# A change to a kernel

A Trainium2 kernel in raw Bass. Each change is traced through the code before it is run; then its result is given, and at the end why.

## The inputs

From the reference program:

~~~python
D_MODEL = 1024
BATCH = 1
SEQ = 1024
DEPTH = 1
DEC_BATCH = 8
DEC_SEQ = 8
PAST_LEN = 1024
PAGE_SIZE = 128
M_HEADS = 4
M_DQK = 128
M_DV = D_MODEL // M_HEADS
M_CHUNK = 64
A_HEADS = 16
A_KV = 4
A_HD = D_MODEL // A_HEADS
A_GROUP = A_HEADS // A_KV
WINDOW = 128
WIN_CACHE = min(WINDOW, PAST_LEN)
D_FF = 4 * D_MODEL
EPS = 1e-6
F_BIAS = 3.0
_SIZES = (M_HEADS * M_DQK, M_HEADS * M_DQK, M_HEADS * M_DV, M_HEADS * M_DV, M_HEADS, M_HEADS,
          A_HEADS * A_HD, A_KV * A_HD, A_KV * A_HD, D_MODEL, D_MODEL)
D_IN = 2 * M_HEADS * M_DQK + 2 * M_HEADS * M_DV + 2 * M_HEADS + A_HEADS * A_HD + 2 * A_KV * A_HD + 2 * D_MODEL
kernel_name = 'hybrid_mlstm_swa_sink_decoder_step'
_drawn_inputs = setup_inputs
def setup_inputs(seed: int = 0) -> dict:
    key = jax.random.key(seed)
    ks = jax.random.split(key, 20)
    nrm = lambda k, shape, scale: jax.random.normal(k, shape, jnp.float32) * scale
    b_i = nrm(ks[9], (DEPTH, M_HEADS), 0.1)
    b_f = F_BIAS + nrm(ks[10], (DEPTH, M_HEADS), 0.5)
    return {
        'x_prompt': nrm(ks[0], (BATCH, SEQ, D_MODEL), 1.0),
        'x_sample': nrm(ks[1], (DEC_BATCH, DEC_SEQ, D_MODEL), 1.0),
        'state_C': nrm(ks[2], (DEPTH, DEC_BATCH, M_HEADS, M_DQK, M_DV), 0.3),
        'state_n': nrm(ks[3], (DEPTH, DEC_BATCH, M_HEADS, M_DQK), 1.0),
        'state_m': jax.random.uniform(ks[4], (DEPTH, DEC_BATCH, M_HEADS), jnp.float32, -1.0, 1.0),
        'cache_k': nrm(ks[5], (DEPTH, DEC_BATCH, WIN_CACHE, A_KV, A_HD), 1.0),
        'cache_v': nrm(ks[6], (DEPTH, DEC_BATCH, WIN_CACHE, A_KV, A_HD), 1.0),
        'norm_attn': 1.0 + nrm(ks[7], (DEPTH, D_MODEL), 0.02),
        'w_in': nrm(ks[8], (DEPTH, D_MODEL, D_IN), D_MODEL ** -0.5),
        'b_gate': jnp.concatenate([b_i, b_f], axis=-1),
        'mlstm_norm': 1.0 + nrm(ks[11], (DEPTH, M_HEADS * M_DV), 0.02),
        'sinks': nrm(ks[12], (DEPTH, A_HEADS), 0.5),
        'w_out': nrm(ks[13], (DEPTH, D_MODEL, D_MODEL), D_MODEL ** -0.5),
        'norm_mlp': 1.0 + nrm(ks[14], (DEPTH, D_MODEL), 0.02),
        'w_up': nrm(ks[15], (DEPTH, D_MODEL, D_FF), D_MODEL ** -0.5),
        'w_down': nrm(ks[16], (DEPTH, D_FF, D_MODEL), D_FF ** -0.5),
        'norm_final': 1.0 + nrm(ks[17], (D_MODEL,), 0.02),
    }
def setup_inputs(seed=0):
    import zlib
    import numpy as np
    out = dict(_drawn_inputs(seed))
    spreads = {}
    factors = {'mlstm_norm': 21.572, 'sinks': 200.0, 'norm_mlp': 9.047, 'norm_final': 23.528}
    for name, (base, spread) in spreads.items():
        noise = np.random.default_rng([zlib.crc32(name.encode()), seed]).standard_normal(out[name].shape)
        drawn = base * np.exp(spread * noise) if base else spread * noise
        out[name] = __import__('jax').numpy.asarray(drawn.astype(out[name].dtype))
    for name, factor in factors.items():
        out[name] = (out[name] * factor).astype(out[name].dtype)
    return out
~~~

## The kernel

This version passes the check below. Parts that the changes do not touch are left out, as marked.

~~~python
from contextlib import ExitStack
import concourse.bass as bass
from concourse import mybir
F32 = mybir.dt.float32
F32R = mybir.dt.float32r
ALU = mybir.AluOpType
ACT = mybir.ActivationFunctionType
P = 128
D = 1024
SEQ = 1024
NSEQ = 8
DSEQ = 8
T = SEQ + NSEQ * DSEQ
NT = (T + P - 1) // P
KT = D // P
MH = 4
DK = 128
DV = 256
VA = DV + 1
HD = 64
NKV = 4
GRP = 4
# ... lines 23 to 25 left out
BIG = 1e30
C_MQ, C_MK, C_MV, C_MO = 0, 512, 1024, 2048
C_GATE = 3072
C_AQ = 3080
C_AK = 4104
C_AV = 4360
C_GA = 4616
C_GB = 5640
WCOLS = 256
BLK = KT * (WCOLS + 8)
CHUNKS = [(0, 384), (384, 384), (768, 320)]
QK_SCALE = float(DK) ** -0.5
ATT_SCALE = float(HD) ** -0.5
NG = FF // WCOLS
# ... lines 40 to 49 stand in the diff
BLOCKS = block_list()
NPROJ = len(BLOCKS) - 4
NATURAL = ("v", "av", "out")
def n_units(b):
    return NT if BLOCKS[b][0] in NATURAL else 2 * len(CHUNKS)
# ... lines 55 to 57 left out
B_MLP = len(BLOCKS)
RING = 3
UP_UNITS = 2 * len(CHUNKS)
DN_UNITS = 2 * NT
def units_of(first, last):
    return [(b, u) for b in range(first, last + 1) for u in range(n_units(b))]
def spread(units, slots):
    n, out, at = sum(slots), [], 0
    for k in range(len(slots)):
        upto = -(-len(units) * sum(slots[:k + 1]) // n)
        out.append(units[at:upto])
# ... lines 69 to 75 stand in the diff
        for _u in range(n_units(_b)):
            GATES[_b, _u] = len(GATES)
def layer_kernel(nc, x_prompt, x_sample, state_C, state_n, state_m, cache_k, cache_v, norm_attn, w_in, b_gate,
                 mlstm_norm, sinks, w_out, norm_mlp, w_up, w_down, norm_final,
                 y_prompt, y_sample, p_C, p_n, p_m, p_k, p_v, s_C, s_n, s_m, s_k, s_v):
# ... lines 81 to 89 left out
    gate_rows = nc.dram_tensor("gate_rows", (2, MH, T), F32, kind="Internal").ap()
    ends_dram = nc.dram_tensor("ends_dram", (MH, 16), F32, kind="Internal").ap()
    mask_dram = nc.dram_tensor("mask_dram", (DSEQ, NSEQ * 192), F32, kind="Internal").ap()
    ctx = ExitStack()
    with ctx:
# ... lines 95 to 101 left out
        bank = [ctx.enter_context(nc.psum_tensor(f"bank{n}", [P, 512], F32)) for n in range(8)]
        ident = sb("ident", [P, P])
# ... lines 104 to 119 left out
        sig = sb("sig", [P, 2, 384])
# ... lines 121 to 126 left out
        with s:
# ... lines 128 to 141 left out
            with ExitStack() as s2:
                a2 = scope_alloc(s2)
# ... lines 144 to 147 left out
                kwz = a2("kwz", [64, NSEQ, P])
                hjunk = a2("hjunk", [P, DV])
                wgt = a2("wgt", [P, 2, 2, P])
                qs = a2("qs", [P, 2, 2, P])
                kw = a2("kw", [P, 2, 2, P])
            a2 = a
            row_i = a2("row_i", [MH, T])
            row_f = a2("row_f", [MH, T])
            row_t = a2("row_t", [MH, T])
            row_b = a2("row_b", [MH, T])
            row_m = a2("row_m", [MH, T])
            row_x = a2("row_x", [MH, T])
            row_r = a2("row_r", [MH, T])
            q4 = a2("q4", [P, T])
        vaug = (vaug0, vaug1)
# ... lines 163 to 176 stand in the diff
                smask = a2("smask", [P, NSEQ, 192])
                kc = a2("kc", [P, 2, NKV * HD])
                vc = a2("vc", [P, 2, NKV * HD])
                kcT = a2("kcT", [P, 2, 2, P])
                sprob = a2("sprob", [P, 2, 192])
                spT = a2("spT", [P, 2, P])
                o2 = a2("o2", [P, P])
                qsmp = a2("qsmp", [P, 2, NSEQ, GRP, DSEQ])
                sst = a2("sst", [P, 2, 6])
                kout = a2("kout", [P, 2, NKV * HD])
        with ExitStack() as s:
            a = scope_alloc(s)
            x2 = a("x2", [P, NT, D])
            hid_hi = a("hid_hi", [P, 2, 2, T], F32R)
            hid_lo = a("hid_lo", [P, 2, 2, T], F32R)
# ... lines 192 to 201 left out
        consts = sem("consts")
# ... lines 203 to 209 left out
        free_a = sem("free_a")
# ... lines 211 to 244 left out
        ml_t = sem("ml_t")
# ... lines 246 to 251 left out
        cin_out = sem("cin_out")
        pc_out = sem("pc_out")
# ... lines 254 to 258 left out
        at_p0 = sem("at_p0")
        at_p1 = sem("at_p1")
        at_v = sem("at_v")
        at_o = sem("at_o")
# ... lines 263 to 298 left out
        def mq(p, hh, at):
            return hT[:, p * GRP + hh, at]
        def mk(p, hh, at):
            return hT[:, p * GRP + 2 + hh, at]
        def half_view(n, rows):
            return bank[n][:, :].rearrange("p (k t) -> p k t", t=P)[:, :, 0:rows]
        RAW_DMAS = [{"aq": 4, "mo": 4, "ga": 4, "gb": 4, "out": 4}.get(x[0], 1) for x in BLOCKS]
# ... lines 306 to 308 left out
        def by_group(v):
            return v.rearrange("t (g c) -> t g c", g=GRP)
        def cols(i):
            return slice(i * P, i * P + rows_of(i))
        def done_before(b):
            if b < NPROJ:
                return gemm_a, FIRST_UNIT[b + 1]
# ... lines 316 to 322 stand in the diff
        def _(sp):
            def load_block(b):
                kind = BLOCKS[b][0]
                if b >= 2:
# ... lines 327 to 333 left out
                elif kind in ("v", "mk", "mq", "av", "ak"):
                    c0 = {"v": C_MV, "mk": C_MK, "mq": C_MQ, "av": C_AV, "ak": C_AK}[kind]
                    c0 += WCOLS * (BLOCKS[b][1] if len(BLOCKS[b]) > 1 else 0)
                    sp.dma_start(r, w_in_k[:, :, c0:c0 + WCOLS]).then_inc(raw_in[b % 2], 16)
                elif kind == "out":
                    cq = BLOCKS[b][1]
                    src = w_out[0].rearrange("(p h g c) n -> h p c g n", p=2, h=2, g=GRP)
                    for h in range(2):
                        for p in range(2):
                            sp.dma_start(r[64 * h:64 * h + 64, GRP * p:GRP * p + GRP, :],
                                         src[h, p, :, :, cq * WCOLS:(cq + 1) * WCOLS]).then_inc(raw_in[b % 2], 16)
                else:
                    c0 = {"aq": C_AQ, "mo": C_MO, "ga": C_GA, "gb": C_GB}[kind]
                    _, p, gg = BLOCKS[b]
                    for h in range(2):
                        for g in range(2):
                            at = c0 + (2 * p + h) * 256 + (2 * gg + g) * HD
                            sp.dma_start(r[:, :, (2 * g + h) * HD:(2 * g + h + 1) * HD],
                                         w_in_k[:, :, at:at + HD]).then_inc(raw_in[b % 2], 16)
            def small(dst, src):
                sp.dma_start(dst, src, allow_slow_non_contiguous=True).then_inc(const_in, 16)
# ... lines 355 to 403 left out
            def load_cin(n):
                p, hh, half = n // 4, n // 2 % 2, n % 2
                h = 2 * p + hh
                if n >= 2:
                    sp.wait_ge(cin_out, 32 * 4 * p if n % 4 < 2 else 32 * (n - 1))
                sp.dma_start(Cin[:, half, :, 0:DV],
                             state_C[0, 4 * half:4 * half + 4, h].rearrange("b k v -> k b v")).then_inc(cin_in[half], 16)
                sp.dma_start(Cin[:, half, :, DV:VA],
                             state_n[0, 4 * half:4 * half + 4, h].rearrange("b k -> k b").unsqueeze(2),
                             allow_slow_non_contiguous=True).then_inc(cin_in[half], 16)
            def store_cin(n):
                p, hh, half = n // 4, n // 2 % 2, n % 2
                h = 2 * p + hh
                sp.wait_ge(ml_sc, 4 * (n + 1))
                sp.dma_start(s_C[0, 4 * half:4 * half + 4, h].rearrange("b k v -> k b v"),
                             Cin[:, half, :, 0:DV]).then_inc(cin_out, 16)
                sp.dma_start(s_n[0, 4 * half:4 * half + 4, h].rearrange("b k -> k b").unsqueeze(2),
                             Cin[:, half, :, DV:VA], allow_slow_non_contiguous=True).then_inc(cin_out, 16)
# ... lines 422 to 425 left out
            def mlstm(p):
# ... lines 427 to 439 left out
                sp.dma_start(p_C[0, 0, 2 * p:2 * p + 2].rearrange("h k v -> k h v"),
                             Cst[:, :, 0:DV]).then_inc(pc_out, 16)
                sp.dma_start(p_n[0, 0, 2 * p:2 * p + 2].rearrange("h k -> k h").unsqueeze(2),
                             Cst[:, :, DV:VA], allow_slow_non_contiguous=True).then_inc(pc_out, 16)
# ... lines 444 to 446 left out
                fill(FILL_ML[p][2 * NT - 2])
                for n in range(4 * p + 2, 4 * p + 4):
                    store_cin(n)
                fill(FILL_ML[p][2 * NT - 1])
# ... lines 451 to 458 stand in the diff
                for n in range(16):
                    sp.dma_start(smask[n * DSEQ:(n + 1) * DSEQ, :, :].rearrange("t b c -> t (b c)"),
                                 mask_dram).then_inc(mask_io, 16)
                fill(FILL_ATT[32])
                for s in range(NSEQ):
# ... lines 464 to 468 left out
                    if s >= 1:
                        fill(FILL_ATT[33 + 2 * (s - 1)])
                        fill(FILL_ATT[34 + 2 * (s - 1)])
                fill(FILL_ATT[47])
                fill(FILL_ATT[48])
                sp.wait_ge(ko_e, 2)
                sp.dma_start(p_k[0, 0].rearrange("t h d -> t (h d)"), kout[:, 0, :]).then_inc(out_dma, 16)
                sp.dma_start(p_v[0, 0].rearrange("t h d -> t (h d)"), avn[:, NT - 2, :]).then_inc(out_dma, 16)
                for s in range(NSEQ):
                    at = slice(s * DSEQ, (s + 1) * DSEQ)
                    sp.dma_start(s_k[0, s, WIN - DSEQ:].rearrange("t h d -> t (h d)"),
                                 kout[at, 1, :]).then_inc(out_dma, 16)
                    sp.dma_start(s_v[0, s, WIN - DSEQ:].rearrange("t h d -> t (h d)"),
                                 avn[at, NT - 1, :]).then_inc(out_dma, 16)
# ... lines 483 to 521 left out
            sp.wait_ge(pc_out, 64)
            sp.wait_ge(cin_out, 32 * 8)
# ... lines 524 to 527 left out
        def _(pe):
            def tr(out, in_, rows):
                return nc.tensor.transpose(out, in_, ident[0:rows, 0:rows])
# ... lines 531 to 543 left out
            def proj_unit(b, u):
                n = FIRST_UNIT[b] + u
                if n >= RING:
                    pe.wait_ge(free_a, n - RING + 1)
# ... lines 548 to 562 left out
            def gate_transposes():
                pe.wait_ge(free_a, NT)
# ... lines 565 to 621 left out
            def ml_sampled(p, hh):
# ... lines 623 to 631 left out
                for half in range(2):
                    pe.wait_ge(cin_in[half], 32 * (2 * p + hh + 1))
# ... lines 634 to 649 left out
            def ml_transposes(s):
# ... lines 651 to 658 left out
                last.then_inc(ml_t, 1)
            def mlstm(p):
                pe.wait_ge(free_a, FIRST_UNIT[4 * p + 4])
# ... lines 662 to 679 left out
                    fill(FILL_ML[p][2 * i + 1])
                ml_transposes(s0 + NT - 1)
            def at_scores(u):
                i, kv = divmod(u, NKV)
                p, half = divmod(kv, 2)
# ... lines 685 to 695 stand in the diff
                pe.wait_ge(at_p, u + 1)
                if u > NKV:
                    pe.wait_ge(at_p0, u - NKV)
                if u >= 1:
                    pe.wait_ge(at_p1, u)
                for kb in range(2 if i else 1):
                    kb = kb if i else 1
# ... lines 703 to 722 stand in the diff
                if b >= 1:
                    pe.wait_ge(sk_e, b)
                for p in range(2):
                    last = tr(bank[3][:, p * P:(p + 1) * P], kc[:, b % 2, p * P:(p + 1) * P], P)
                last.then_inc(sk_t, 1)
            def ss_scores(b):
                pe.wait_ge(sk_e, b + 1)
                pe.wait_ge(ss_q, 1)
                if b >= 1:
                    pe.wait_ge(ss_m, b)
                for kv in range(NKV):
                    p, half = divmod(kv, 2)
                    at = slice(64 * half, 64 * half + 64)
# ... lines 736 to 742 stand in the diff
                if b >= 1:
                    pe.wait_ge(ss_te, b)
                tr(bank[5][:, 0:P], sprob[:, b % 2, 0:P], P)
                tr(bank[5][0:64, P:2 * P], sprob[:, b % 2, P:192], P).then_inc(ss_t, 1)
            def ss_values(b):
# ... lines 748 to 751 left out
                nc.tensor.matmul(bank[6][:, 0:256], spT[0:64, 1, :], avn[0:64, NT - 1, :], start=False,
                                 stop=True).then_inc(ss_v, 1)
            def ss_outputs(b):
                pe.wait_ge(ss_o2, b + 1)
                if b >= 1:
                    pe.wait_ge(ss_o, b)
                tr(bank[7][:, 0:P], o2[:, :], P).then_inc(ss_ot, 1)
            def attention():
# ... lines 760 to 765 stand in the diff
                    if u + 1 < n:
# ... lines 767 to 779 stand in the diff
                for b in range(NSEQ):
                    if b + 1 < NSEQ:
                        ss_keys(b + 1)
                    if b >= 1:
                        ss_outputs(b - 1)
                    ss_transposes(b)
                    fill(FILL_ATT[n + 1 + 2 * b])
# ... lines 787 to 789 left out
                    fill(FILL_ATT[n + 2 + 2 * b])
# ... lines 791 to 796 left out
            pe.wait_ge(consts, 1)
# ... lines 798 to 834 left out
            def up(g, wait_b, slot, hslot):
                pe.wait_ge(w_lo_done, wait_b)
                for u in range(UP_UNITS):
                    tile, (c0, cn) = u // 3, CHUNKS[u % 3]
                    n = hslot * UP_UNITS + u
                    pe.wait_ge(free_a, g * UP_UNITS + (PROJ_UNITS + u - 3))
# ... lines 841 to 848 left out
            def down(g, wait_b, slot, hslot):
                pe.wait_ge(w_lo_done, wait_b)
                pe.wait_ge(lo_done, g * UP_UNITS + UP_UNITS)
                for i in range(NT):
                    for half in range(2):
                        d = hslot * DN_UNITS + 2 * i + half
                        pe.wait_ge(free_v, g * DN_UNITS + (OUT_UNITS + 2 * i + half - 3))
# ... lines 856 to 875 left out
        def _(act):
            chain = [0]
            def link(ins):
                chain[0] += 1
                ins.then_inc(act_chain, 1)
                act.wait_ge(act_chain, chain[0])
            def split(b):
                act.wait_ge(raw_in[b % 2], RAW_AT[b])
                n = block_cols(b)
                nc.scalar.activation(w_hi[:, b % 2, 0:n], raw[:, b % 2, 0:n], ACT.Copy).then_inc(w_hi_done, 1)
            def square(t, src, to):
# ... lines 887 to 889 left out
                ins = nc.scalar.activation(to[0:rows, :], src, ACT.Square,
                                           accum_out=stat[0:rows, t // NT, t % NT:t % NT + 1])
                ins.then_inc(norm_sq, 1)
            def round_x(t):
                i = t % NT
                for h in range(2):
# ... lines 896 to 899 left out
                    nc.scalar.activation(xT_hi[:, 4 * h:4 * h + 4, cols(i)], half_view(4 + n % 4, rows_of(i)),
                                         ACT.Copy).then_inc(norm_hi, 1)
            def read_unit(b, u):
                kind = BLOCKS[b][0]
                n = FIRST_UNIT[b] + u
                src = bank[n % RING]
                act.wait_ge(gemm_a, n + 1)
                if kind == "v":
                    r = rows_of(u)
                    off = 8 if b == 0 else 0
                    if b == 0:
                        nc.scalar.activation(gnat[0:r, u, :], src[0:r, 0:8], ACT.Copy)
# ... lines 912 to 914 left out
                    dst = vaug[BLOCKS[b][1] // 2][0:r, u, BLOCKS[b][1] % 2, 0:DV]
                    nc.scalar.activation(dst, src[0:r, off:off + DV], ACT.Copy).then_inc(free_a, 1)
                elif kind == "av":
                    r = rows_of(u)
# ... lines 919 to 936 stand in the diff
                    c0, cn = CHUNKS[u % 3]
# ... lines 938 to 944 stand in the diff
                    act.wait_ge(gate_tp, wait)
                    return nc.scalar.activation(dst[:, at:at + n], bank[b][0:MH, c:c + n], ACT.Identity,
                                                bias=bias[:, :])
                row(row_i, 0, 512, 4, 0, bias_i, 1).then_inc(gate_ev, 1)
# ... lines 949 to 954 left out
                link(nc.scalar.activation(row_t[:, :], row_f[:, :], ACT.Abs))
                link(nc.scalar.activation(row_t[:, :], row_t[:, :], ACT.Exp, scale=-1.0))
                nc.scalar.activation(row_t[:, :], row_t[:, :], ACT.Ln, bias=1.0).then_inc(gate_ln, 1)
            def gate_exps():
                act.wait_ge(gate_arg, 1)
                nc.scalar.activation(row_t[:, :], row_t[:, :], ACT.Exp).then_inc(gate_exp, 1)
                nc.scalar.activation(q4[64:64 + MH, :], row_m[:, :], ACT.Exp, scale=-1.0).then_inc(gate_exp, 1)
                nc.scalar.activation(q4[96:96 + MH, :], row_i[:, :], ACT.Exp).then_inc(gate_exp, 1)
            def ml_first(s):
# ... lines 964 to 972 left out
                for hh in range(2):
                    ins = nc.scalar.activation(kw[0:n, s % 2, hh, :], bank[4][0:n, hh * P:(hh + 1) * P], ACT.Copy,
                                               scale=nat[0:n, i, 3, 2 * p + hh:2 * p + hh + 1])
                ins.then_inc(ml_kw, 1)
                act.wait_ge(ml_wa, s + 1)
                nc.scalar.activation(wgt[0:n, s % 2, :, 0:n], wgt[0:n, s % 2, :, 0:n], ACT.Exp).then_inc(ml_we, 1)
            def ml_second(s):
# ... lines 980 to 982 left out
                for hh in range(2):
                    ins = nc.scalar.activation(small[0:n, s % 2, hh:hh + 1], bank[6 + hh][0:n, DV:VA], ACT.Abs)
                ins.then_inc(ml_ab, 1)
                act.wait_ge(ml_rc, s + 1)
                if s >= 2:
                    act.wait_ge(ml_t, s - 1)
                nc.scalar.activation(hh_b[0:n, s % 2, :, 0, :], by_group(bank[6][0:n, 0:DV]), ACT.Copy,
                                     scale=small[0:n, s % 2, 2:3]).then_inc(ml_h0, 1)
                for hh in range(2):
# ... lines 992 to 994 left out
                    ins = nc.scalar.activation(by_group(hjunk[0:n, :]), hh_b[0:n, s % 2, :, hh, :], ACT.Square,
                                               accum_out=small[0:n, s % 2, 4 + hh:5 + hh])
                    ins.then_inc(ml_ss, 1)
            def ml_third(s):
                p, i = divmod(s, S_PER)
                n = rows_of(i)
                act.wait_ge(ml_t, s + 1)
# ... lines 1002 to 1025 left out
            def at_exps(u):
                i = u // NKV
                lo = 0 if i else P
                act.wait_ge(at_m, u + 1)
                nc.scalar.activation(ast[:, u % 2, 3, :], ast[:, u % 2, 3, :], ACT.Exp)
                for g in range(GRP):
                    v = prob[:, u % 2, g, lo:]
                    ins = nc.scalar.activation(v, v, ACT.Exp, bias=ast[:, u % 2, 2, g:g + 1], scale=ATT_SCALE,
                                               accum_out=ast[:, u % 2, 4, g:g + 1])
                ins.then_inc(at_e, 1)
            def at_prev(u):
# ... lines 1037 to 1052 stand in the diff
                    act.wait_ge(ss_s, b - 1)
                nc.scalar.activation(kcT[:, b % 2, :, :], bank[3][:, 0:256].rearrange("c (p w) -> c p w", p=2),
                                     ACT.Copy).then_inc(sk_e, 1)
            def ss_exps(b):
                act.wait_ge(ss_m, b + 1)
                nc.scalar.activation(sst[:, b % 2, 3:4], sst[:, b % 2, 3:4], ACT.Exp)
                nc.scalar.activation(sprob[:, b % 2, :], sprob[:, b % 2, :], ACT.Exp, bias=sst[:, b % 2, 2:3],
                                     scale=ATT_SCALE, accum_out=sst[:, b % 2, 4:5]).then_inc(ss_e, 1)
            def ss_pT(b):
# ... lines 1062 to 1064 left out
                nc.scalar.activation(spT[:, 0, :], bank[5][:, 0:P], ACT.Copy)
                nc.scalar.activation(spT[0:64, 1, :], bank[5][0:64, P:2 * P], ACT.Copy).then_inc(ss_te, 1)
            def ss_out(b):
                act.wait_ge(ss_ot, b + 1)
                for half in range(2):
                    at = slice(64 * half, 64 * half + 64)
                    src = bank[7][at, 0:P].rearrange("c (p h r) -> c p h r", p=2, h=2)[:, :, half, :]
                    dst = aqT[at, :, SEQ + b * DSEQ:SEQ + (b + 1) * DSEQ]
                    for p in range(2):
                        ins = nc.scalar.activation(dst[:, p * GRP:(p + 1) * GRP, :],
                                                   src[:, p, :].rearrange("c (g t) -> c g t", g=GRP), ACT.Copy)
                ins.then_inc(ss_o, 1)
            def attention_act():
                n = 8 * NKV
                at_exps(0)
                for u in range(n):
                    at_prev(u)
# ... lines 1082 to 1088 stand in the diff
                fill(FILL_ATT[n])
                ss_keys(0)
                ss_exps(0)
                for b in range(NSEQ):
                    if b + 1 < NSEQ:
# ... lines 1094 to 1097 left out
                    fill(FILL_ATT[n + 1 + 2 * b])
                    if b + 1 < NSEQ:
                        ss_exps(b + 1)
                    fill(FILL_ATT[n + 2 + 2 * b])
# ... lines 1102 to 1130 left out
            for i in range(NT):
                nc.scalar.activation(xT_hi[:, :, cols(i)], hT[:, :, cols(i)], ACT.Copy).then_inc(mg_hi, 1)
# ... lines 1133 to 1135 left out
            def split_mlp(raw_n, slot):
                act.wait_ge(raw_in[slot], raw_n)
                n = KT * WCOLS
                nc.scalar.activation(w_hi[:, slot, 0:n], raw[:, slot, 0:n], ACT.Copy).then_inc(w_hi_done, 1)
# ... lines 1140 to 1148 left out
            def read_up(g, hslot, raw_n, slot):
                for u in range(UP_UNITS):
# ... lines 1151 to 1157 left out
                    nc.scalar.activation(relu[:, u % 2, 0:cn], bank[n % 4][:, 0:cn], ACT.Relu).then_inc(free_a, 1)
                    act.wait_ge(free_a, g * UP_UNITS + (PROJ_UNITS + u + 1))
# ... lines 1160 to 1176 left out
        def _(dve):
            chain = [0]
            def link(ins):
                chain[0] += 1
                ins.then_inc(dve_chain, 1)
                dve.wait_ge(dve_chain, chain[0])
# ... lines 1183 to 1187 left out
            def normalise(t, src, dst, wait_slot):
# ... lines 1189 to 1194 left out
            def norm_tile(t, src, dst):
# ... lines 1196 to 1198 left out
                normalise(t, src, dst, slot).then_inc(norm_xn, 1)
# ... lines 1200 to 1208 left out
            def gate_scans():
                dve.wait_ge(gate_ln, 1)
                dve.wait_ge(consts, 3)
# ... lines 1212 to 1214 left out
                for b in range(NSEQ):
                    at = slice(SEQ + b * DSEQ, SEQ + (b + 1) * DSEQ)
                    ins = nc.vector.tensor_tensor_scan(row_m[:, at], row_f[:, at], row_i[:, at], sm_rows[:, b:b + 1],
# ... lines 1218 to 1223 left out
                def spread(v, c, n):
                    return v.unsqueeze(2).broadcast_to([MH, c, n])
# ... lines 1226 to 1235 left out
            def gate_ends():
# ... lines 1237 to 1240 left out
                nc.vector.tensor_copy(m_out[:, NSEQ:NSEQ + 1], row_m[:, SEQ - 1:SEQ]).then_inc(gate_fin, 1)
            def gate_columns():
                dve.wait_ge(gate_q4, 3)
                for b, i0, k, r in ((4, 0, 4, P), (5, 4, 4, P), (6, 8, 1, 64)):
                    for q in range(4):
                        if q != 1:
                            src = bank[b][0:r, 0:k * P].rearrange("t (i q h) -> t i q h", q=4, h=32)[:, :, q, 0:MH]
                            ins = nc.vector.tensor_copy(nat[0:r, i0:i0 + k, q, :], src)
                ins.then_inc(gate_nat, 1)
            def ml_first(s):
# ... lines 1251 to 1255 left out
                if s == 0:
                    dve.wait_ge(gate_nat, 1)
                    dve.wait_ge(consts, 3)
                mask = causal if n == P else causal8
                for hh in range(2):
                    ins = nc.vector.scalar_tensor_tensor(wgt[0:n, s % 2, hh, 0:n], bc[0:n, s % 2, hh, 0:n],
                                                         nat[0:n, i, 0, 2 * p + hh:2 * p + hh + 1], mask[0:n, 0:n],
                                                         ALU.add, ALU.min)
                ins.then_inc(ml_wa, 1)
# ... lines 1265 to 1269 left out
            def ml_norm(s):
                n = rows_of(s % S_PER)
                dve.wait_ge(ml_rs, s + 1)
                for hh in range(2):
                    v = hh_b[0:n, s % 2, :, hh, :]
                    ins = nc.vector.tensor_scalar(v, v, small[0:n, s % 2, 6 + hh:7 + hh], None, ALU.mult)
                ins.then_inc(ml_hn, 1)
            def sampled_states(p, hh):
                for b in range(NSEQ):
                    dve.wait_ge(ml_su, (2 * p + hh) * NSEQ + b + 1)
                    v = Cin[:, b // 4, b % 4, :]
                    nc.vector.scalar_tensor_tensor(v, v, dec[:, 2 * p + hh, 8 + b:9 + b], bank[4 + b % 2][:, 0:VA],
                                                   ALU.mult, ALU.add).then_inc(ml_sc, 1)
            def ml_second(s):
# ... lines 1284 to 1288 left out
                ins = nc.vector.reciprocal(small[0:n, s % 2, 2:4], small[0:n, s % 2, 2:4])
                ins.then_inc(ml_rc, 1)
# ... lines 1291 to 1293 left out
                if i < NT - 1:
# ... lines 1295 to 1301 left out
                    for hh in range(2):
                        ins = nc.vector.scalar_tensor_tensor(Cst[:, hh, :], Cst[:, hh, :],
                                                             dec[:, 2 * p + hh, i:i + 1], bank[4 + hh][:, 0:VA],
                                                             ALU.mult, ALU.add)
                    ins.then_inc(ml_c, 1)
# ... lines 1307 to 1314 left out
            def mlstm_dve(p):
                s0 = p * S_PER
# ... lines 1317 to 1325 left out
                        fill(FILL_ML[p][2 * i])
                        ml_first(s + 1)
                    fill(FILL_ML[p][2 * i + 1])
            def at_mask(u):
                i, kv = divmod(u, NKV)
# ... lines 1331 to 1337 stand in the diff
                for g in range(GRP):
                    src = bank[3 + g // 2][:, (g % 2) * 256 + lo:(g % 2) * 256 + 256]
                    ins = nc.vector.tensor_tensor_reduce(out=prob[:, u % 2, g, lo:], in0=src, in1=amask[:, lo:],
                                                         scale=1.0, scalar=-BIG, op0=ALU.add, op1=ALU.max,
                                                         accum_out=st[:, 0, g:g + 1])
                link(ins)
                sk = sink_b[:, kv * GRP:(kv + 1) * GRP]
                link(nc.vector.scalar_tensor_tensor(st[:, 1, :], st[:, 0, :], ATT_SCALE, sk, ALU.mult, ALU.max))
                nc.vector.tensor_scalar(st[:, 2, :], st[:, 1, :], -1.0, None, ALU.mult)
                nc.vector.tensor_tensor(st[:, 3, :], sk, st[:, 1, :], ALU.subtract).then_inc(at_m, 1)
            def at_divide(u):
                lo = 0 if u >= NKV else P
                dve.wait_ge(at_e, u + 1)
                st = ast[:, u % 2]
                link(nc.vector.tensor_tensor(st[:, 5, :], st[:, 4, :], st[:, 3, :], ALU.add))
                link(nc.vector.reciprocal(st[:, 5, :], st[:, 5, :]))
                for g in range(GRP):
                    v = prob[:, u % 2, g, lo:]
                    ins = nc.vector.tensor_scalar(v, v, st[:, 5, g:g + 1], None, ALU.mult)
# ... lines 1357 to 1365 stand in the diff
                    dve.wait_ge(mask_io, 16 * 17)
                if b >= 2:
                    dve.wait_ge(ss_t, b - 1)
                st = sst[:, b % 2]
                link(nc.vector.tensor_tensor_reduce(out=sprob[:, b % 2, :], in0=bank[4][:, 0:192], in1=smask[:, b, :],
                                                    scale=1.0, scalar=-BIG, op0=ALU.add, op1=ALU.max,
                                                    accum_out=st[:, 0:1]))
                link(nc.vector.scalar_tensor_tensor(st[:, 1:2], st[:, 0:1], ATT_SCALE, sink_s[:, :], ALU.mult, ALU.max))
                nc.vector.tensor_scalar(st[:, 2:3], st[:, 1:2], -1.0, None, ALU.mult)
                nc.vector.tensor_tensor(st[:, 3:4], sink_s[:, :], st[:, 1:2], ALU.subtract).then_inc(ss_m, 1)
            def ss_divide(b):
                dve.wait_ge(ss_e, b + 1)
                st = sst[:, b % 2]
                link(nc.vector.tensor_tensor(st[:, 5:6], st[:, 4:5], st[:, 3:4], ALU.add))
                link(nc.vector.reciprocal(st[:, 5:6], st[:, 5:6]))
                v = sprob[:, b % 2, :]
                nc.vector.tensor_scalar(v, v, st[:, 5:6], None, ALU.mult).then_inc(ss_p, 1)
            def ss_gather(b):
# ... lines 1384 to 1386 left out
                if b == 0:
                    link(nc.vector.memset(o2[:, :], 0.0))
                for kv in range(NKV):
                    at = slice(32 * kv, 32 * kv + 32)
                    half = kv % 2
                    ins = nc.vector.tensor_copy(o2[at, 64 * half:64 * half + 64], bank[6][at, kv * HD:(kv + 1) * HD])
                ins.then_inc(ss_o2, 1)
# ... lines 1394 to 1406 stand in the diff
                                                .rearrange("c g (b t) -> c g b t", t=DSEQ))
                ins.then_inc(ss_q, 1)
                fill(FILL_ATT[n])
                ss_mask(0)
                ss_divide(0)
                for b in range(NSEQ):
                    fill(FILL_ATT[n + 1 + 2 * b])
# ... lines 1414 to 1417 left out
                    fill(FILL_ATT[n + 2 + 2 * b])
            def gated(b, u):
                kind, p, gg = BLOCKS[b]
                m = GATES[b, u]
                tile, (c0, cn) = u // 3, CHUNKS[u % 3]
                j = p * GRP + 2 * gg + tile
# ... lines 1424 to 1429 stand in the diff
                    dve.wait_ge(sg_use, m - 5)
                    nc.vector.tensor_tensor(h, h, g, ALU.mult).then_inc(sg_use, 1)
                else:
                    a = aqT[:, j, c0:c0 + cn]
                    dve.wait_ge(sg_use, 48)
                    link(nc.vector.tensor_tensor(a, a, g, ALU.mult))
                    nc.vector.tensor_tensor(h, h, a, ALU.add).then_inc(sg_use, 1)
# ... lines 1437 to 1468 left out
            for cq in range(4):
                for i in range(NT):
# ... lines 1471 to 1478 left out
                    nc.vector.tensor_tensor(v, bank[m % 4][0:r, 0:WCOLS], v, ALU.add).then_inc(free_v, 1)
# ... lines 1480 to 1492 left out
            def hidden(g, hslot, count, slot):
                for u in range(UP_UNITS):
                    tile, (c0, cn) = u // 3, CHUNKS[u % 3]
                    dve.wait_ge(free_a, g * UP_UNITS + (PROJ_UNITS + u + 1))
# ... lines 1497 to 1505 left out
            def accumulate(g, hslot, i):
                for half in range(2):
                    r = rows_of(i)
                    d = hslot * DN_UNITS + 2 * i + half
                    dve.wait_ge(gemm_v, g * DN_UNITS + (OUT_UNITS + 2 * i + half + 1))
                    v = x2[0:r, i, half * 512:half * 512 + 512]
                    nc.vector.tensor_tensor(v, bank[4 + d % 4][0:r, :], v, ALU.add).then_inc(free_v, 1)
# ... lines 1513 to 1537 left out
        def _(pool):
            chain = [0]
            def link(ins):
                chain[0] += 1
                ins.then_inc(pool_chain, 1)
                pool.wait_ge(pool_chain, chain[0])
            def keep_where(t, pattern, base, ch, op, fill):
                return nc.gpsimd.affine_select(out=t, in_=t, compare_op=op, fill=fill, base=base, pattern=pattern,
                                               channel_multiplier=ch)
            nc.gpsimd.memset(neghalf[:, :], -0.5)
            link(nc.gpsimd.memset(ident[:, :], 0.0))
            keep_where(ident[:, :], [[-1, P]], 0, 1, ALU.not_equal, 1.0).then_inc(consts, 1)
# ... lines 1550 to 1570 left out
            nc.gpsimd.memset(q4[:, :], 0.0).then_inc(consts, 1)
            link(nc.gpsimd.memset(row_r[:, :], 1.0))
            nc.gpsimd.memset(row_r[:, 0:SEQ:P], 0.0)
            nc.gpsimd.memset(row_r[:, SEQ:T:DSEQ], 0.0).then_inc(consts, 1)
            def ml_query(s):
# ... lines 1576 to 1578 left out
                if i == 0:
                    pool.wait_ge(free_a, FIRST_UNIT[4 * p + 4])
# ... lines 1581 to 1586 left out
                for hh in range(2):
                    dst = qz[:, hh, :].rearrange("c (b x) -> c b x", x=72)[:, :, 0:DSEQ]
                    ins = nc.gpsimd.tensor_tensor(dst, mq(p, hh, cols(i)).rearrange("c (b t) -> c b t", t=DSEQ),
                                                  bc[:, s % 2, 2 + hh, 0:n].rearrange("c (b t) -> c b t", t=DSEQ),
                                                  ALU.mult)
                ins.then_inc(ml_qs, 1)
# ... lines 1593 to 1611 left out
            for p in range(2):
                if p:
                    pool.wait_ge(pc_out, 32)
                    nc.gpsimd.memset(Cst[:, :, :], 0.0).then_inc(ml_cl, 1)
                s0 = p * S_PER
                ml_query(s0)
                for s in range(s0, s0 + S_PER):
                    if s + 1 < s0 + S_PER:
                        ml_query(s + 1)
                    if s == s0 + NT - 2:
                        ml_keys(s + 1, 0)
                    if s == s0 + NT - 1:
                        ml_keys(s, 1)
                    ml_rms(s)
            pool.wait_ge(cin_out, 32 * 8)
# ... lines 1627 to 1637 stand in the diff
            keep_where(old, [[0, NSEQ], [1, P]], -1, -1, ALU.is_ge, -BIG)
            link(keep_where(new, [[0, NSEQ], [0, NSEQ], [-1, DSEQ]], 0, 1, ALU.is_ge, -BIG))
            keep_where(new, [[1, NSEQ], [-1, NSEQ], [0, DSEQ]], 0, 0, ALU.is_equal, -BIG).then_inc(mask_made, 1)
            for t in range(NT, 3 * NT):
                rms(t)
_INS = ["x_prompt", "x_sample", "state_C", "state_n", "state_m", "cache_k", "cache_v", "norm_attn", "w_in", "b_gate",
        "mlstm_norm", "sinks", "w_out", "norm_mlp", "w_up", "w_down", "norm_final"]
_OUTS = [(1, SEQ, D), (NSEQ, DSEQ, D), (1, 1, MH, DK, DV), (1, 1, MH, DK), (1, 1, MH),
         (1, 1, WIN, NKV, HD), (1, 1, WIN, NKV, HD), (1, NSEQ, MH, DK, DV), (1, NSEQ, MH, DK), (1, NSEQ, MH),
         (1, NSEQ, WIN, NKV, HD), (1, NSEQ, WIN, NKV, HD)]
# ... lines 1648 to 1663 left out
~~~

## The check

Each version is built for the chip and then run in the instruction-level simulator with its race detector on. The run must end, and the outputs must be finite and agree with the reference within bounds. A version can fail by a data race, a semaphore race, a deadlock, NaN or inf, wrong values, a read of memory that it has not written, or a refusal by the build. The simulator fills memory that was never written with NaN and refuses most reads of bytes that still belong to an earlier tile. The race detector takes semaphore waits and drains, with what follows from them, as order. Queue order serves between TensorE's matmuls and transposes, except in the row-tile case below; on another engine it does not order a compute instruction's write after an earlier compute instruction's read, whatever the distance. It also counts as data races, when nothing orders them, two engines on one PSUM bank and 32-partition quadrant, reads included; two matmuls from different row tiles of one tiling mode into one bank and quadrant; and two Pool instructions in which different Q7 cores both read or both write the same 16 partitions, the cores being counted from each operand's start partition. A wait on an engine's compute instruction covers its earlier compute instructions. Most reads of SBUF or PSUM bytes last written under another tensor's name are refused, padding included.

## Change 1, to the kernel above

~~~diff
--- before.py
+++ after.py
@@ -40,10 +40,10 @@
 def rows_of(i):
     return P if i < NT - 1 else T - P * (NT - 1)
 def block_list():
-    out = [("v", 0), ("v", 1), ("mk", 0), ("mq", 0), ("v", 2), ("v", 3), ("mk", 1), ("mq", 1), ("av",), ("ak",)]
-    out += [(kind, 0, 0) for kind in ("mo", "ga")]
-    out += [("aq", p, gg) for p in range(2) for gg in range(2)]
-    out += [(kind, p, gg) for p, gg in ((0, 1), (1, 0), (1, 1)) for kind in ("mo", "ga")]
+    out = [("v", 0), ("v", 1), ("mk", 0), ("mq", 0), ("v", 2), ("v", 3), ("mk", 1), ("mq", 1)]
+    out += [("av",), ("mo", 0, 0), ("ga", 0, 0), ("mo", 0, 1)]
+    out += [("ak",)] + [("aq", p, gg) for p in range(2) for gg in range(2)]
+    out += [("ga", 0, 1)] + [(kind, 1, gg) for gg in range(2) for kind in ("mo", "ga")]
     out += [("gb", p, gg) for p in range(2) for gg in range(2)]
     out += [("out", cq) for cq in range(4)]
     return out
@@ -69,7 +69,7 @@
         at = upto
     return out
 FILL_ML = [spread(units_of(4, 7), [2, 1] * NT), spread(units_of(8, 11), [2, 1] * NT)]
-FILL_ATT = spread(units_of(16, 21), [3] * 32 + [20] + [3] * 16)
+FILL_ATT = spread(units_of(17, 21), [3] * 32 + [20] + [3] * 16)
 GATES = {}
 for _b in range(NPROJ):
     if BLOCKS[_b][0] in ("mo", "ga", "gb"):
@@ -163,14 +163,14 @@
         with ExitStack() as s:
             a = scope_alloc(s)
             a("under_hT", [P, KT, T])
-            akT = a("akT", [P, 2, T])
             avn = a("avn", [P, NT, NKV * HD])
+            akz = a("akz", [P, NKV, T])
             aqT = a("aqT", [P, KT, T])
             with ExitStack() as s2:
                 a2 = scope_alloc(s2)
                 amask = a2("amask", [P, 2 * P])
                 prob = a2("prob", [P, 2, GRP, 2 * P])
-                pT = a2("pT", [P, 2, GRP * P])
+                pT = a2("pT", [P, 2, 2, GRP * P])
                 ast = a2("ast", [P, 2, 6, GRP])
             with ExitStack() as s2:
                 a2 = scope_alloc(s2)
@@ -316,7 +316,7 @@
             return gemm_v, NT * (b - NPROJ + 1)
         S_PER = NT
         ML_BLOCKS = ((4, 7), (8, 11))
-        AQ_BLOCKS = (12, 15)
+        AQ_BLOCKS = (12, 16)
         GB_BLOCKS = (22, 25)
         block = ctx.enter_context(nc.Block())
         @block.sync
@@ -451,8 +451,8 @@
             def attention():
                 for u in range(8 * NKV):
                     fill(FILL_ATT[u])
-                sp.wait_ge(at_v, 8 * NKV)
-                sp.wait_ge(at_o, 8 * NKV)
+                sp.wait_ge(at_v, 4 * NKV)
+                sp.wait_ge(at_o, 4 * NKV)
                 sp.wait_ge(mask_made, 1)
                 sp.dma_start(mask_dram, smask[0:DSEQ, :, :].rearrange("t b c -> t (b c)")).then_inc(mask_io, 16)
                 sp.wait_ge(mask_io, 16)
@@ -685,11 +685,10 @@
                 lo = 0 if i else P
                 if u >= 1:
                     pe.wait_ge(at_m, u)
-                at = slice(64 * half, 64 * half + 64)
                 for g in range(GRP):
                     out = bank[3 + g // 2][:, (g % 2) * 256 + lo:(g % 2) * 256 + 256]
-                    last = nc.tensor.matmul(out, aqT[at, p * GRP + g, cols(i)],
-                                            akT[at, p, (i - 1) * P + lo:(i + 1) * P], start=True, stop=True)
+                    last = nc.tensor.matmul(out, aqT[:, p * GRP + g, cols(i)],
+                                            akz[:, kv, (i - 1) * P + lo:(i + 1) * P], start=True, stop=True)
                 last.then_inc(at_s, 1)
             def at_transposes(u):
                 i, kv = divmod(u, NKV)
@@ -703,20 +702,21 @@
                     for g in range(GRP):
                         last = tr(bank[5 + kb][:, g * P:(g + 1) * P], prob[:, u % 2, g, kb * P:(kb + 1) * P], P)
                 last.then_inc(at_t, 1)
-            def at_values(u):
-                i, kv = divmod(u, NKV)
-                half = kv % 2
-                if u >= 1:
-                    pe.wait_ge(at_o, u)
-                out = bank[7][64 * half:64 * half + 64, :]
-                for kb in range(2):
-                    if kb:
-                        pe.wait_ge(at_p1, u + 1)
-                    elif i:
-                        pe.wait_ge(at_p0, u + 1 - NKV)
-                    if kb or i:
-                        last = nc.tensor.matmul(out, avn[:, i - 1 + kb, kv * HD:(kv + 1) * HD], pT[:, kb, :],
-                                                start=(kb == 0 or i == 0), stop=(kb == 1))
+            def at_values(pair):
+                i, p = divmod(pair, 2)
+                if pair >= 1:
+                    pe.wait_ge(at_o, pair)
+                for half in range(2):
+                    u, kv = 2 * pair + half, 2 * p + half
+                    for kb in range(2):
+                        if kb:
+                            pe.wait_ge(at_p1, u + 1)
+                        elif i:
+                            pe.wait_ge(at_p0, u + 1 - NKV)
+                        if kb or i:
+                            last = nc.tensor.matmul(bank[7][64 * half:64 * half + 64, :],
+                                                    avn[:, i - 1 + kb, kv * HD:(kv + 1) * HD], pT[:, half, kb, :],
+                                                    start=(kb == 0 or i == 0), stop=(kb == 1))
                 last.then_inc(at_v, 1)
             def ss_keys(b):
                 pe.wait_ge(kc_in[b % 2], 32 * (b // 2 + 1))
@@ -736,7 +736,7 @@
                     q = qsmp[at, p, b, :, :].rearrange("c g t -> c (g t)")
                     out = bank[4][32 * kv:32 * kv + 32, :]
                     nc.tensor.matmul(out[:, 0:P], q, kcT[at, b % 2, p, :], start=True, stop=True)
-                    last = nc.tensor.matmul(out[:, P:192], q, akT[at, p, SEQ:T], start=True, stop=True)
+                    last = nc.tensor.matmul(out[:, P:192], q, akz[at, kv, SEQ:T], start=True, stop=True)
                 last.then_inc(ss_s, 1)
             def ss_transposes(b):
                 pe.wait_ge(ss_p, b + 1)
@@ -760,6 +760,7 @@
                 pe.wait_ge(free_a, FIRST_UNIT[AQ_BLOCKS[1] + 1])
                 pe.wait_ge(ml_te, 2 * S_PER)
                 pe.wait_ge(ml_sc, 4 * NSEQ)
+                pe.wait_ge(consts, 4)
                 n = 8 * NKV
                 at_scores(0)
                 for u in range(n):
@@ -767,13 +768,16 @@
                         at_scores(u + 1)
                     at_transposes(u)
                     fill(FILL_ATT[u])
-                    at_values(u)
+                    if u % 2:
+                        at_values(u // 2)
                 for x, i in enumerate((NT - 2, NT - 1)):
-                    for p in range(2):
-                        last = tr(bank[5 + x][0:rows_of(i), p * P:(p + 1) * P], akT[:, p, cols(i)], P)
+                    for kv in range(NKV):
+                        at = slice(64 * (kv % 2), 64 * (kv % 2) + 64)
+                        last = nc.tensor.transpose(bank[5 + x][0:rows_of(i), kv * HD:(kv + 1) * HD],
+                                                   akz[at, kv, cols(i)], ident[at, at])
                     last.then_inc(ko_t, 1)
                 fill(FILL_ATT[n])
-                pe.wait_ge(at_o, n)
+                pe.wait_ge(at_o, n // 2)
                 pe.wait_ge(ko_e, 2)
                 ss_keys(0)
                 ss_scores(0)
@@ -919,18 +923,23 @@
                     if u == 0:
                         act.wait_ge(ml_su, 2 * NSEQ)
                     nc.scalar.activation(avn[0:r, u, :], src[0:r, 0:WCOLS], ACT.Copy).then_inc(free_a, 1)
-                elif kind in ("mk", "mq", "ak", "aq"):
+                elif kind == "ak":
+                    tile, (c0, cn) = u // 3, CHUNKS[u % 3]
+                    if u == 0:
+                        act.wait_ge(cin_out, 32 * 8)
+                        act.wait_ge(pc_out, 64)
+                        act.wait_ge(ml_t, 2 * S_PER)
+                    for half in range(2):
+                        at = slice(64 * half, 64 * half + 64)
+                        ins = nc.scalar.activation(akz[at, 2 * tile + half, c0:c0 + cn], src[at, 0:cn], ACT.Copy)
+                    ins.then_inc(free_a, 1)
+                elif kind in ("mk", "mq", "aq"):
                     tile, (c0, cn) = u // 3, CHUNKS[u % 3]
                     if kind == "aq":
-                        if b == AQ_BLOCKS[0] and u == 0:
-                            act.wait_ge(cin_out, 32 * 8)
-                            act.wait_ge(pc_out, 64)
-                            act.wait_ge(ml_t, 2 * S_PER)
                         j = BLOCKS[b][1] * GRP + 2 * BLOCKS[b][2] + tile
                         dst = aqT[:, j, c0:c0 + cn]
                     else:
-                        at = slice(c0, c0 + cn)
-                        dst = akT[:, tile, at] if kind == "ak" else (mk if kind == "mk" else mq)(BLOCKS[b][1], tile, at)
+                        dst = (mk if kind == "mk" else mq)(BLOCKS[b][1], tile, slice(c0, c0 + cn))
                     nc.scalar.activation(dst, src[:, 0:cn], ACT.Copy,
                                          scale=QK_SCALE if kind == "mq" else 1.0).then_inc(free_a, 1)
                 else:
@@ -938,7 +947,7 @@
                     m = GATES[b, u]
                     if m >= 2:
                         act.wait_ge(sg_use, m - 1)
-                    nc.scalar.activation(sig[:, m % 2, 0:cn], src[:, 0:cn], ACT.Sigmoid).then_inc(free_a, 1)
+                    nc.scalar.activation(sig[:, m % 2, 0:cn], src[:, 0:cn], ACT.Exp, scale=-1.0).then_inc(free_a, 1)
             def gate_rows_act():
                 act.wait_ge(const_in, 16 * 9)
                 def row(dst, at, n, b, c, bias, wait):
@@ -1037,16 +1046,12 @@
                 if u < NKV:
                     return
                 act.wait_ge(at_t, u + 1)
-                act.wait_ge(at_v, u)
-                nc.scalar.activation(pT[:, 0, :], bank[5][:, :], ACT.Copy).then_inc(at_p0, 1)
-            def at_out(u):
-                i, kv = divmod(u, NKV)
-                p, half = divmod(kv, 2)
-                at = slice(64 * half, 64 * half + 64)
-                act.wait_ge(at_v, u + 1)
-                nc.scalar.activation(aqT[at, p * GRP:(p + 1) * GRP, cols(i)],
-                                     bank[7][at, :].rearrange("c (g t) -> c g t", g=GRP),
-                                     ACT.Copy).then_inc(at_o, 1)
+                act.wait_ge(at_v, u // 2)
+                nc.scalar.activation(pT[:, u % 2, 0, :], bank[5][:, :], ACT.Copy).then_inc(at_p0, 1)
+            def at_out(pair):
+                i, p = divmod(pair, 2)
+                act.wait_ge(at_v, pair + 1)
+                nc.scalar.activation(aqT[:, p * GRP:(p + 1) * GRP, cols(i)], half_view(7, P), ACT.Copy).then_inc(at_o, 1)
             def ss_keys(b):
                 act.wait_ge(sk_t, b + 1)
                 if b >= 2:
@@ -1082,7 +1087,8 @@
                     if u + 1 < n:
                         at_exps(u + 1)
                     fill(FILL_ATT[u])
-                    at_out(u)
+                    if u % 2:
+                        at_out(u // 2)
                 act.wait_ge(ko_t, 2)
                 nc.scalar.activation(kout[:, 0, :], bank[5][:, 0:256], ACT.Copy).then_inc(ko_e, 1)
                 nc.scalar.activation(kout[0:64, 1, :], bank[6][0:64, 0:256], ACT.Copy).then_inc(ko_e, 1)
@@ -1331,7 +1337,7 @@
                 lo = 0 if i else P
                 dve.wait_ge(at_s, u + 1)
                 if u == 0:
-                    dve.wait_ge(consts, 6)
+                    dve.wait_ge(consts, 5)
                 if u >= 2:
                     dve.wait_ge(at_t, u - 1)
                 st = ast[:, u % 2]
@@ -1357,9 +1363,9 @@
                 ins.then_inc(at_p, 1)
             def at_own(u):
                 dve.wait_ge(at_t, u + 1)
-                if u >= 1:
-                    dve.wait_ge(at_v, u)
-                nc.vector.tensor_copy(pT[:, 1, :], bank[6][:, :]).then_inc(at_p1, 1)
+                if u >= 2:
+                    dve.wait_ge(at_v, u // 2)
+                nc.vector.tensor_copy(pT[:, u % 2, 1, :], bank[6][:, :]).then_inc(at_p1, 1)
             def ss_mask(b):
                 dve.wait_ge(ss_s, b + 1)
                 if b == 0:
@@ -1394,13 +1400,15 @@
             def attention_dve():
                 n = 8 * NKV
                 at_mask(0)
+                at_divide(0)
                 for u in range(n):
-                    at_divide(u)
                     if u + 1 < n:
                         at_mask(u + 1)
                     at_own(u)
+                    if u + 1 < n:
+                        at_divide(u + 1)
                     fill(FILL_ATT[u])
-                dve.wait_ge(at_v, n)
+                dve.wait_ge(at_v, n // 2)
                 for p in range(2):
                     ins = nc.vector.tensor_copy(qsmp[:, p, :, :, :].rearrange("c b g t -> c g b t"),
                                                 aqT[:, p * GRP:(p + 1) * GRP, SEQ:T]
@@ -1424,6 +1432,8 @@
                 dve.wait_ge(free_a, FIRST_UNIT[b] + u + 1)
                 h = hT[:, j, c0:c0 + cn]
                 g = sig[:, m % 2, 0:cn]
+                link(nc.vector.tensor_scalar(g, g, 1.0, None, ALU.add))
+                link(nc.vector.reciprocal(g, g))
                 if kind == "mo":
                     nc.vector.scalar_tensor_tensor(h, h, mnorm[:, j:j + 1], g, ALU.mult, ALU.mult).then_inc(sg_use, 1)
                 elif kind == "ga":
@@ -1627,11 +1637,13 @@
             pool.wait_ge(pc_out, 64)
             pool.wait_ge(ml_hn, 2 * S_PER)
             pool.wait_ge(ml_t, 2 * S_PER)
+            for kv in range(NKV):
+                link(nc.gpsimd.memset(akz[64 * (1 - kv % 2):64 * (1 - kv % 2) + 64, kv, :], 0.0))
             link(nc.gpsimd.memset(amask[:, :], 0.0))
-            keep_where(amask[:, 0:P], [[1, P]], -1, -1, ALU.is_ge, -BIG).then_inc(consts, 2)
+            keep_where(amask[:, 0:P], [[1, P]], -1, -1, ALU.is_ge, -BIG).then_inc(consts, 1)
             keep_where(amask[:, P:2 * P], [[-1, P]], 0, 1, ALU.is_ge, -BIG).then_inc(consts, 1)
-            pool.wait_ge(at_v, 8 * NKV)
-            pool.wait_ge(at_o, 8 * NKV)
+            pool.wait_ge(at_v, 4 * NKV)
+            pool.wait_ge(at_o, 4 * NKV)
             link(nc.gpsimd.memset(smask[0:DSEQ, :, :], 0.0))
             old = smask[0:DSEQ, :, 0:P]
             new = smask[0:DSEQ, :, P:192].rearrange("t b (c u) -> t b c u", u=DSEQ)
~~~

### Trace

1. Hunks in order.
- `block_list`: blocks 8-11 become av, mo00, ga00, mo01. Block 12 is ak, 13-16 are aq, 17-21 are ga01, mo10, ga10, mo11, ga11, 22-25 are gb.
- `FILL_ATT`: blocks 17-21.
- Allocation: `avn` comes first. `akT [P,2,T]` becomes `akz [P,4,T]`. `pT` gains a slot axis.
- `AQ_BLOCKS = (12, 16)`.
- SP: `at_v` and `at_o` waits go from 32 to 16.
- PE `at_scores`: 128-partition contraction against `akz`, banks 3 and 4.
- PE `at_values`: per pair, bank 7.
- PE `ss_scores`: reads `akz[at, kv]`.
- PE `attention`: adds `consts >= 4`. The k-out transposes now come from `akz[at]` into banks 5 and 6. Waits `at_o >= 16`.
- ACT `read_unit`: new ak branch takes over three waits. Sigmoid becomes Exp(-x).
- ACT `at_prev`, `at_out`: per-pair counts.
- DVE: `consts >= 5`, `at_own` slots, `at_divide` moved, `at_v >= 16`. `gated` adds +1 and a reciprocal on `sig`.
- Pool: four memsets on `akz`. `consts` increments become 1 and 1. Waits go to 16.

2. `consts`. Pool increments: ident gives 1, `q4` gives 2, `row_r` gives 3, which matches `dve.wait_ge(consts, 3)`. The old 2+1 gave 6, the old constant. The new values are 4 and 5. PE's `>= 4` is met by the first `keep_where`, which follows the linked `akz` memsets. DVE's `>= 5` covers both halves of `amask`. All increments come from one engine, so each value has one producer.

3. Who writes `akz` before it is read? ACT writes `akz[at, 2*tile+half]`: kv 0 rows 0-63, kv 1 rows 64-127, and the same for kv 2 and 3. The three chunks cover 384+384+320 = 1088 = T. Pool zeroes rows 64-127 for even kv and rows 0-63 for odd kv. The two sets are disjoint and together complete. Both writers wait on `cin_out` 256, `pc_out` 64 and `ml_t` 18 before touching the reused bytes. PE waits on `free_a >= FIRST_UNIT[17]` and `consts >= 4`. Consecutive Pool memsets are separated by `link`. Every byte is written under the new name before the first score.

4. Full-partition read of `aqT` in `at_scores(u)`. Does it meet `at_out` overwriting `aqT[:, p*4:(p+1)*4, cols(i)]`? Pair 0 holds u = 0 and 1. PE order is scores(0), scores(1), transposes(0), scores(2), transposes(1), values(0). `at_out(0)` waits `at_v >= 1`, which covers both earlier score groups. Scores(2) reads p = 1, a different slice. The last pair, 15, follows scores(30) and scores(31) in the same way. The foreign half of q is finite and multiplies zeros, so the scores are unchanged.

5. `pT` slots and `at_v`/`at_o` counts. `at_v` gets 16 increments and `at_o` gets 16, matching every new wait. `at_own(2)` writes slot 0 after `at_v >= 1`, and values(0) read that slot. `at_own(3)` writes slot 1 after the same value. `at_prev(4)` waits `at_v >= 2`, and `at_prev(31)` waits 15. Values(2), for u = 4 and 5, waits `at_p0` 1 then 2 and `at_p1` 5 then 6. Bank 7 is rewritten only after `at_o >= pair`. The two halves sit on partitions 0-63 and 64-127, different quadrants, each group opening with `start=True`. For i = 0 only kb = 1 runs, with start set. The slots are protected on each trip run.

6. Progress in the loop. DVE runs mask(0), divide(0), then per trip mask(u+1), own(u), divide(u+1). `own(u)` needs `at_t >= u+1`, which needs `at_p >= u+1` from divide(u), issued one trip earlier. `divide(u+1)` needs `at_exps(u+1)`, which ACT issues after `at_prev(u)` and before `at_out`. `at_out(u//2)` needs values, which needs `own(u)` and `at_prev(u)`, both earlier on their queues. No cycle appears among these waits. The `fill` bodies are left out.

7. Gates. The order gives mo00 m = 0-5, ga00 6-11, mo01 12-17, ga01 18-23, so `sg_use >= m - 5` still names the matching mo unit, and gb still begins at 48. ACT rewrites `sig[m%2]` after `sg_use >= m-1`, an increment on the last DVE instruction of unit m-2, which covers the two new writes. The add follows `free_a`, and each new instruction is linked to the next. The gate pre-activations are of order 1 to 5 with these weight scales, so exp(-x) is finite and 1/(1+exp(-x)) is the sigmoid. mo01 now runs inside `FILL_ML[1]` and touches `hT` j = 2, 3. Those hold pair-0 results, finished in `mlstm(0)`, while pair 1 uses j = 4-7.

8. `avn` moved to the front of its scope and is written during `mlstm(1)` after `ml_su >= 16`. It takes 9×256×4 = 9216 bytes where `akT` took 8704 bytes. The tensors of the earlier scope that lie underneath are left out, as are the sizes needed for a space total.

9. The k-out transposes. The old lines read `akT[:, p, cols(i)]` with `ident[0:128, 0:128]`, all from one row tile. The new loop runs:
- x = 0, kv 0: operands on partitions 0-63, output `bank[5][0:128, 0:64]`.
- kv 1: operands on partitions 64-127, output `bank[5][0:128, 64:128]`.
- kv 2: partitions 0-63, columns 128-191.
- kv 3: partitions 64-127, columns 192-255.
- x = 1: the same four into `bank[6][0:64]`.

The Trainium skill, "TensorE: Matmul & The Clock Gate", states that a transpose is a matmul and that the row of the tile position follows the start partition of the operands. So kv 0 uses row tile 0 and kv 1 uses row tile 64, both with 64 rows and the same output partitions, hence one tiling mode. Both write all four quadrants of bank 5. The shapes are legal: input 64×128, identity 64×64, output 128×64 fp32.

10. Is there an order between kv 0 and kv 1? The loop body holds only the transpose. The sole increment is `last.then_inc(ko_t, 1)` after kv 3, and no `pe.wait_ge` stands between them. The check accepts TensorE queue order except across row tiles of one tiling mode in one bank and quadrant. The Trainium skill, "PSUM — Partial Sum Buffer", states that different row tiles may not write one bank at the same time and that software must synchronise them. It also states that disjoint columns of one bank and quadrant still collide. Nothing closes this: the kv 0 and kv 1 transposes are an unordered pair on bank 5.

11. `ss_scores` also alternates row tiles, but each kv writes `bank[4][32*kv:32*kv+32]`, its own quadrant, and both matmuls of one kv share a row tile. `akz[at, kv, SEQ:T]` is the half that ACT wrote. This code comes after step 9 in any case.

12. Weighing. Counts, first writes of `akz`, slots and progress close on printed lines (steps 2-7). Space and the bytes beneath `avn` cannot be judged from the printed lines. The pair in steps 9 and 10 has no wait on any schedule and is reached at the end of prompt attention. The forecast is a reported data race on PSUM bank 5 between transposes from row tiles 0 and 64.

Verdict before the run: it fails with a data race (chance of passing: 6 in 100).

### Result

The version failed with a data race.

~~~text
PsumBankConflict: PSUM bank conflict (core 0): PE WRITE(bank5) and the earlier PE WRITE(bank5) both use PSUM bank 5, partitions 0-31, and nothing orders them: the earlier instruction is PE instruction #4072 and engine PE is only synchronized with PE instructions through #4067. PSUM collision: two Tensor Engine matmuls from different row tiles (stationary operands at SBUF partitions 0 and 64, tiling mode 64x128) write the same PSUM bank quadrant (partitions 0-127 and 0-127) without ordering. The PE array runs different row tiles of one tiling mode concurrently; on trn2 this is NRT error 1004 (PSUM_COLLISION) at 4 or more fp32 columns per matmul and silently wrong sums at 1-2 columns.
Prior Instruction I-5148 :  PE Matmult out=[dt.float32@bank5_set:[[512, 128], [1, 64]]] in=[dt.float32@ident_set:[[128, 64], [1, 64]], dt.float32@akz_set+896:[[4352, 64], [1, 128]]] start_tensor_calc=True stop_tensor_calc=True is_transpose=True tile_size=(64, 128) tile_position=(0, 0) 
Current Instruction I-5149 :  PE Matmult out=[dt.float32@bank5_set+64:[[512, 128], [1, 64]]] in=[dt.float32@ident_set+8256:[[128, 64], [1, 64]], dt.float32@akz_set+280512:[[4352, 64], [1, 128]]] start_tensor_calc=True stop_tensor_calc=True is_transpose=True tile_size=(64, 128) tile_position=(64, 0) 
~~~

## Trying a fix

Steps 9 and 10 found this fault: I-5148 (`kv` 0, `tile_position` (0, 0)) and I-5149 (`kv` 1, (64, 0)) write bank 5 unordered. The `ident[at, at]` transposes can be given one row tile. A full contraction over `akz`, whose foreign half is zero, supplies it for both banks.

~~~diff
--- before.py
+++ after.py
@@ -774,6 +774,6 @@
                     for kv in range(NKV):
                         at = slice(64 * (kv % 2), 64 * (kv % 2) + 64)
-                        last = nc.tensor.transpose(bank[5 + x][0:rows_of(i), kv * HD:(kv + 1) * HD],
-                                                   akz[at, kv, cols(i)], ident[at, at])
+                        last = nc.tensor.matmul(bank[5 + x][0:rows_of(i), kv * HD:(kv + 1) * HD],
+                                                akz[:, kv, cols(i)], ident[:, at], start=True, stop=True)
                     last.then_inc(ko_t, 1)
                 fill(FILL_ATT[n])
~~~

All eight products contract 128 partitions from partition 0, so queue order serves within banks 5 and 6. Column d selects row 64 * (kv % 2) + d of `akz`, giving the same `kout` layout; the zero half adds nothing. Counts and space stay unchanged. Disjoint columns, with each product a single matmul of `start=True, stop=True` so that no group is left open, make each `start=True` harmless. The remaining risk is a later fault that this one hid, such as reused bytes under `x2` or a wait in left-out lines. A pass is likely. Chance of passing: 84 in 100.

The patched version passed the check.

The run confirms the cure in the simulator, outputs included; the patched version was not run on a chip. No wait was added. The k-out step gives up its 64-partition PE transposes for matmuls against half of `ident`'s columns; the rest of the change stays. The fault that the forecast feared behind this one did not show.

## Why change 1 failed

The rule comes from the check, and the Trainium skill, "PSUM — Partial Sum Buffer", gives it too: matmuls from different row tiles of one tiling mode may not write one bank and quadrant without synchronisation. Before the change, `tr(..., akT[:, p, cols(i)], P)` always started at partition 0. A chip would be harmed: that page reports error 1004 from 4 fp32 columns per matmul, and these wrote 64 (not run on a chip).

The trace in hindsight. Steps 9 and 10 decided it, and they hold: the bank, the two row tiles and the missing wait are those of the message.

Steps 2, 6 and 7 rested partly on left-out lines (Pool setup, `fill`, the `hT` writes), and step 8 left space and the bytes under `avn` open. The patched version keeps those lines and passes, which settles them for the simulator.

To carry over. When a change slices the operands of a matmul or PE transpose to start at different SBUF partitions, list the row tile, bank and output quadrants of each one. Different row tiles of one tiling mode writing one bank and quadrant need a semaphore wait or a drain between them, even at disjoint columns. Using one row tile for all of them, as the patch does, or a separate bank for each row tile, needs neither.
